# A change to a kernel

A Trainium2 kernel in raw Bass. Each change is traced through the code before it is run; then its result is given, and at the end why.

## The inputs

From the reference program:

~~~python
D_MODEL = 1024
BATCH = 1
SEQ = 256
DEPTH = 2
GRID_W = 64
CTX_LEN = 256
CHUNK = 128
Q_BLOCK = 128
ROPE_THETA = 10000.0
EPS = 1e-6
A_GROUPS = 4
A_GROUP_DIM = 128
A_WIDTH = A_GROUPS * A_GROUP_DIM
B_HEADS = 4
B_KV_HEADS = 2
B_HEAD_DIM = 128
B_Q_WIDTH = B_HEADS * B_HEAD_DIM
B_KV_WIDTH = B_KV_HEADS * B_HEAD_DIM
AB_IN_WIDTH = 2 * A_WIDTH + B_Q_WIDTH + 2 * B_KV_WIDTH
AB_OUT_WIDTH = A_WIDTH + B_Q_WIDTH
C_HEADS = 8
C_Q_RANK = 384
C_KV_RANK = 256
C_NOPE = 128
C_ROPE = 64
C_V = 128
D_FF = 2816
N_EXPERTS = 8
TOP_K = 2
D_FF_EXPERT = 3584
kernel_name = 'hybrid_gmlp_gqa_mla_moe_diffusion_trunk'
_drawn_inputs = setup_inputs
def setup_inputs(seed: int = 0) -> dict:
    key = jax.random.key(seed)
    keys = iter(jax.random.split(key, 40))
    f32 = jnp.float32
    def normal(shape, scale):
        return jax.random.normal(next(keys), shape, f32) * scale
    def gain(shape):
        return 1.0 + normal(shape, 0.02)
    ne = (DEPTH + 1) // 2
    no = DEPTH // 2
    return {
        'x': normal((BATCH, SEQ, D_MODEL), 1.0),
        'c': normal((BATCH, D_MODEL), 1.0),
        'ctx': normal((BATCH, CTX_LEN, D_MODEL), 1.0),
        'c_ctx': normal((D_MODEL,), 1.0),
        'ada_w': normal((DEPTH, D_MODEL, 6 * D_MODEL), 0.5 * D_MODEL ** -0.5),
        'ada_b': normal((DEPTH, 6 * D_MODEL), 0.02),
        'g_pre_mix': gain((DEPTH, D_MODEL)),
        'g_post_mix': gain((DEPTH, D_MODEL)),
        'g_pre_ffn': gain((DEPTH, D_MODEL)),
        'g_post_ffn': gain((DEPTH, D_MODEL)),
        'ab_w_in': normal((ne, D_MODEL, AB_IN_WIDTH), D_MODEL ** -0.5),
        'a_norm_g': gain((ne, A_WIDTH)),
        'a_ws': normal((ne, A_GROUPS, CHUNK, CHUNK), CHUNK ** -0.5),
        'a_bs': normal((ne, A_GROUPS, CHUNK), 0.02),
        'b_qnorm_g': gain((ne, B_HEAD_DIM)),
        'b_knorm_g': gain((ne, B_HEAD_DIM)),
        'ab_w_out': normal((ne, AB_OUT_WIDTH, D_MODEL), AB_OUT_WIDTH ** -0.5),
        'ffn_w_in': normal((ne, D_MODEL, 2 * D_FF), D_MODEL ** -0.5),
        'ffn_w_out': normal((ne, D_FF, D_MODEL), D_FF ** -0.5),
        'mla_w_dq': normal((no, D_MODEL, C_Q_RANK), D_MODEL ** -0.5),
        'mla_qnorm_g': gain((no, C_Q_RANK)),
        'mla_w_uq': normal((no, C_Q_RANK, C_HEADS * (C_NOPE + C_ROPE)), C_Q_RANK ** -0.5),
        'mla_w_dkv': normal((no, D_MODEL, C_KV_RANK + C_ROPE), D_MODEL ** -0.5),
        'mla_kvnorm_g': gain((no, C_KV_RANK)),
        'mla_w_ukv': normal((no, C_KV_RANK, C_HEADS * (C_NOPE + C_V)), C_KV_RANK ** -0.5),
        'mla_w_o': normal((no, C_HEADS * C_V, D_MODEL), (C_HEADS * C_V) ** -0.5),
        'moe_router': normal((no, D_MODEL, N_EXPERTS), D_MODEL ** -0.5),
        'moe_w_in': normal((no, N_EXPERTS, D_MODEL, 2 * D_FF_EXPERT), D_MODEL ** -0.5),
        'moe_w_out': normal((no, N_EXPERTS, D_FF_EXPERT, D_MODEL), D_FF_EXPERT ** -0.5),
    }
def setup_inputs(seed=0):
    import zlib
    import numpy as np
    out = dict(_drawn_inputs(seed))
    spreads = {}
    factors = {'g_pre_mix': 2.855,
     'g_post_mix': 2.866,
     'g_post_ffn': 5.996,
     'a_norm_g': 3.491,
     'a_bs': 3.044,
     'b_qnorm_g': 8.0,
     'b_knorm_g': 7.067,
     'mla_qnorm_g': 6.852,
     'mla_kvnorm_g': 3.679}
    for name, (base, spread) in spreads.items():
        noise = np.random.default_rng([zlib.crc32(name.encode()), seed]).standard_normal(out[name].shape)
        drawn = base * np.exp(spread * noise) if base else spread * noise
        out[name] = jnp.asarray(drawn.astype(out[name].dtype))
    for name, factor in factors.items():
        out[name] = (out[name] * factor).astype(out[name].dtype)
    return out
~~~

## The kernel

This version passes the check below. Parts that the changes do not touch are left out, as marked.

~~~python
from contextlib import ExitStack
import numpy as np
import concourse.bass as bass
from concourse import mybir
ALU = mybir.AluOpType
ACT = mybir.ActivationFunctionType
AXX = mybir.AxisListType.X
F32 = mybir.dt.float32
F32R = mybir.dt.float32r
BF16 = mybir.dt.bfloat16
I32 = mybir.dt.int32
U32 = mybir.dt.uint32
P = 128
D = 1024
KD = D // P
SEQ = 256
CTX = 256
NTOK = SEQ + CTX
NB = NTOK // P
LB = SEQ // P
GRID_W = 64
EPS = 1e-6
HD = 128
CROPE = 64
CQ, CKV = 384, 256
# ... lines 26 to 28 left out
UNIT = 2048
RAW = 6
SPL = 3
# ... lines 32 to 34 left out
N_ADA = 0
N_ABIN = N_ADA + 2 * 24
N_ABOUT = N_ABIN + 8
N_FIN = N_ABOUT + 4
N_FOUT = N_FIN + 22
N_MLA = N_FOUT + 11
N_MOE = N_MLA + 13
C_ID, C_TRI, C_IOTA = 0, 128, 256
C_CB, C_SB = 512, 768
C_CC, C_SC = 1024, 1152
C_SEL, C_BC, C_EPS, C_I8 = 1280, 1282, 1538, 1539
C_N = 1552
def constants():
# ... lines 48 to 52 left out
    row, col = (tok // GRID_W).astype(np.float32), (tok % GRID_W).astype(np.float32)
# ... lines 54 to 71 left out
def trunk(nc, x, c, ctx, c_ctx, ada_w, ada_b, g_pre_mix, g_post_mix, g_pre_ffn, g_post_ffn,
# ... lines 73 to 76 left out
    with es:
        def sb(name, shape, dt=F32):
            return es.enter_context(nc.sbuf_tensor(name, shape, dt))
        def sem(name):
            return es.enter_context(nc.semaphore(name))
        raw = [sb(f"raw{i}", [P, UNIT]) for i in range(RAW)]
        high = [sb(f"high{i}", [P, UNIT], F32R) for i in range(SPL)]
        low = [sb(f"low{i}", [P, UNIT], F32R) for i in range(SPL)]
        X = sb("X", [P, NB, D])
        ah = sb("ah", [P, KD * NTOK], F32R)
        al = sb("al", [P, KD * NTOK], F32R)
        tmp = sb("tmp", [P, 2 * 512])
        K = sb("K", [P, C_N])
        mixc = sb("mixc", [P, 1280])
        vec = sb("vec", [P, 64])
        modc = sb("modc", [P, 2, 2, 2, KD, 2])
        scol = sb("scol", [P, 2, 2, KD, 2])
        sc = sb("sc", [P, 160])
# ... lines 95 to 97 left out
        work = sb("work", [P, 11 * 1024])
        PS = es.enter_context(nc.psum_tensor("PS", [P, 8, 512], F32))
        gg_dram = nc.dram_tensor("gg_scratch", [6, P, D], F32).ap()
        ident = K[:, C_ID:C_ID + P]
        xn = work[:, 0:NB * D].rearrange("p (b d) -> p b d", b=NB)
        raw_loaded = [sem(f"raw_loaded{i}") for i in range(RAW)]
        high_made = sem("high_made")
        low_made = [sem(f"low_made{i}") for i in range(SPL)]
        unit_used = sem("unit_used")
        def load_unit(sp, n, src, it=0):
            if n >= RAW:
                m = makers(n)
                sp.wait_ge(low_made[n % SPL], m * ((n - RAW) // SPL + 1) + it * (2 * m))
            dst = raw[n % RAW][:, 0:src.shape[1] * src.shape[2]].rearrange("p (a n) -> p a n", a=src.shape[1])
            sp.dma_start(dst, src).then_inc(raw_loaded[n % RAW], 16)
        def split_high(act, n, it=0, width=UNIT):
            act.wait_ge(raw_loaded[n % RAW], 16 * (n // RAW + 1) + it * 16)
            if n >= SPL:
                act.wait_ge(unit_used, n - SPL + 1 + it * 6)
            act.activation(high[n % SPL][:, 0:width], raw[n % RAW][:, 0:width], ACT.Copy).then_inc(high_made, 1)
        def makers(n):
            return 2 if n % SPL == SPL - 1 else 1
        def split_low(eng, n, it, c0, c1):
            eng.wait_ge(high_made, n + 1 + it * 6)
            eng.tensor_tensor(low[n % SPL][:, c0:c1], raw[n % RAW][:, c0:c1],
                              high[n % SPL][:, c0:c1].bitcast(F32), ALU.subtract).then_inc(low_made[n % SPL], 1)
        def vector_low(dve, n, it=0, width=UNIT):
            split_low(dve, n, it, 0 if makers(n) == 1 else width // 2, width)
        def pool_low(pool, n, it=0, width=UNIT):
            split_low(pool, n, it, 0, width // 2)
        def unit_ready(pe, n, it=0):
            m = makers(n)
            pe.wait_ge(low_made[n % SPL], m * (n // SPL + 1) + it * (2 * m))
# ... lines 131 to 136 left out
        ahk = ah[:, :].rearrange("p (k t) -> p k t", k=KD)
        alk = al[:, :].rearrange("p (k t) -> p k t", k=KD)
# ... lines 139 to 161 left out
        hh = work[:, 6144:7168].rearrange("p (a n) -> p a n", a=2)
        yg = work[:, 7168:8192]
        SEL = work[:, 8192:8448].rearrange("p (b n) -> p b n", b=2)
        SELT = work[:, 8448:8704]
        RT = work[:, 8704:8768].rearrange("p (k n) -> p k n", k=KD)
        rs = work[:, 8768:9024]
        tab = work[:, 9024:9024 + 6 * (NE + 1)].rearrange("p (t b e) -> p t b e", t=3, b=LB)
        zero16 = work[:, 9216:9472].bitcast(BF16)
        anb, qgb, kgb = mixc[:, 0:512], mixc[:, 512:640], mixc[:, 640:768]
        wsT = mixc[:, 768:1280].rearrange("p (g i) -> p g i", g=4)
        XC = X[:, 2:4, :].rearrange("p b d -> p (b d)")
        sgf = tmp[:, :].rearrange("p (a n) -> p a n", a=2)
        fh = ah[:, 0:2048].rearrange("p (a t) -> p a t", a=4)
        fl = al[:, 0:2048].rearrange("p (a t) -> p a t", a=4)
        cqh, cql = (t[:, 0:768].rearrange("p (k t) -> p k t", k=3) for t in (ah, al))
        ckh, ckl = (t[:, 768:1792].rearrange("p (k t) -> p k t", k=2) for t in (ah, al))
        och, ocl = (t[:, 2048:4096].rearrange("p (k t) -> p k t", k=8) for t in (ah, al))
        xgh, xgl = (t[:, 0:1024].rearrange("p (k t) -> p k t", k=KD) for t in (ah, al))
        hth, htl = (t[:, 1024:2048].rearrange("p (a t) -> p a t", a=2) for t in (ah, al))
        s = {}
        for name in """consts_loaded pack_loaded x_loaded bias_loaded mixc_loaded gpost_loaded gg_loaded gg_stored0 gg_stored1
                rt_loaded out_stored
                pack_turned vec_ready silu_ready act_high act_ready rows_copied cols_done cols_ready
                gate_done gate_made ws_turned ws_ready dve_step
                gelu_made q_copied kv_copied gn_ms gn_root vn_ready mix_done gated cat_turned
                cat_high cat_low qk_turned qk_ready qn_ready kn_ready
                g_done u_done silu_made hid_made fd_high fd_ready
                c_copied c_turned c_scaled c_high c_ready kr_ready kr_turned kr_copied
                qr_done qr_copied qr_ready qr_turned qr_moved qn_done qn_moved kv_done kv_moved
# ... lines 191 to 222 stand in the diff
            dve.wait_ge(s["squared"], squares[2 * i] + nb)
            dve.tensor_scalar(sc[:, MS:MS + nb], sc[:, SS:SS + nb], 1.0 / D, EPS, ALU.mult, ALU.add).then_inc(s["mean_made"], 1)
# ... lines 225 to 269 stand in the diff
            dve.tensor_scalar(sc[:, MS:MS + nb], sc[:, SS:SS + nb], 1.0 / D, EPS, ALU.mult, ALU.add).then_inc(s["mean_made"], 1)
            dve.wait_ge(s["root_made"], 2 * i + 1 + 1)
# ... lines 272 to 281 stand in the diff
        PT = [[work[:, 6144:7168], work[:, 7168:8192]], [tmp[:, :], mixc[:, 0:1024]]]
        qrT = XC[:, 1024:2048].rearrange("p (h t) -> p h t", h=4)
        ATT = [dict(n=16, scale=HD ** -0.5), dict(n=16, scale=(HD + CROPE) ** -0.5)]
        MX, NBI, SUM, REC = 16, 32, 48, 64
        def att_keys(a, i):
            return (0, NTOK) if a == 1 or i < 8 else (SEQ, CTX)
        def att_pe(pe, a):
            m = att[a]
            n = ATT[a]["n"]
            def scores(i):
# ... lines 292 to 295 left out
                if a == 0:
                    h, t0 = (i // 2) % 4, (SEQ if i >= 8 else 0) + (i % 2) * P
# ... lines 298 to 303 left out
            def turn(i):
# ... lines 305 to 311 left out
                last.then_inc(m["turned"], 1)
            def values(h):
                k0, nk = att_keys(a, 2 * h)
                pe.wait_ge(m["pt"], 2 * h + 2)
                if h >= 2:
                    pe.wait_ge(m["low"], h - 1)
# ... lines 318 to 334 left out
        def att_act(act, a):
            m = att[a]
            n = ATT[a]["n"]
            def exp(i):
                nk = att_keys(a, i)[1]
                act.wait_ge(m["bias"], i + 1)
                if i >= 2:
                    act.wait_ge(m["turned"], i - 1)
                act.activation(PB[a][:, (i % 2) * 512:(i % 2) * 512 + nk], PS[:, i % 2, 0:nk], ACT.Exp,
                               bias=sc[:, NBI + i:NBI + i + 1], scale=ATT[a]["scale"],
                               accum_out=sc[:, SUM + i:SUM + i + 1]).then_inc(m["exp"], 1)
            def copy(i):
                nk = att_keys(a, i)[1]
                h = i // 2
                act.wait_ge(m["turned"], i + 1)
# ... lines 350 to 352 left out
                act.activation(pt[:, 0:nk // P, (i % 2) * P:(i % 2 + 1) * P],
                               PS[:, 2 + i % 2, 0:nk].rearrange("p (k q) -> p k q", q=P), ACT.Copy).then_inc(m["pt"], 1)
            def upper(h):
                act.wait_ge(m["o"], h + 1)
                act.activation(att_out(a, h, (ahk, och)), PS[:, 4 + h % 2, 0:256], ACT.Copy).then_inc(m["high"], 1)
# ... lines 358 to 364 left out
        def att_dve(dve, a, link):
            m = att[a]
            n = ATT[a]["n"]
            def peak(i):
# ... lines 369 to 371 left out
                dve.tensor_scalar(sc[:, NBI + i:NBI + i + 1], sc[:, MX + i:MX + i + 1], -ATT[a]["scale"], None,
                                  ALU.mult).then_inc(m["bias"], 1)
            def norm(i):
# ... lines 375 to 378 left out
                dve.tensor_scalar(p, p, sc[:, REC + i:REC + i + 1], None, ALU.mult).then_inc(m["p"], 1)
            def lower(h):
                dve.wait_ge(m["high"], h + 1)
                dve.tensor_tensor(att_out(a, h, (alk, ocl)), PS[:, 4 + h % 2, 0:256],
                                  att_out(a, h, (ahk, och)).bitcast(F32), ALU.subtract).then_inc(m["low"], 1)
# ... lines 384 to 398 left out
        MLA_W = [4 * CQ] * 2 + [4 * (CKV + CROPE)] * 2 + [1536] * 3 + [2048] * 2 + [2048] * 4
# ... lines 400 to 414 left out
        def _(sp):
            sp.dma_start(K[:, :], consts).then_inc(s["consts_loaded"], 16)
            pk = tmp[:, 0:P]
            for r, n, src in ((0, 8, c[0].rearrange("(k p) -> k p", p=P)), (8, 8, c_ctx.rearrange("(k p) -> k p", p=P)),
# ... lines 419 to 422 left out
                sp.dma_start(pk[r:r + n, :], src).then_inc(s["pack_loaded"], 16)
# ... lines 424 to 443 left out
            for j in range(9, 11):
                fin_pair(N_FIN + 2 * j, 0, j * 256)
            for j in range(11):
                load_unit(sp, N_FOUT + j, fout[:, 2 * j:2 * j + 2, :])
            for j in range(13):
                load_unit(sp, N_MLA + j, mla_src(j))
            def visit(v, e):
                wi, wo_ = rows_of(moe_w_in[0, e]), rows_of(moe_w_out[0, e])
                def up(n, it, col):
                    for j in range(4):
                        load_unit(sp, n + j, wi[:, 4 * (j % 2):4 * (j % 2) + 4, bass.ds(col + (j // 2) * D_FFE, FCH)], it)
                def down(n, it, blk):
                    for j in range(2):
                        load_unit(sp, n + j, wo_[:, bass.ds(blk + 2 * j, 2), :], it)
                up(U0, v * NCH, 0)
                with sp.Fori(0, 3) as i:
# ... lines 460 to 463 left out
            with sp.Fori(0, NE) as e:
                visit(e, e)
            sp.wait_ge(s["route_ready"], 1)
            with sp.Fori(0, NE) as e:
                n = sp.value_load(cnt[0:1, bass.ds(e, 1)], min_val=0, max_val=SEQ)
                with sp.If(n > P):
                    visit(e + NV, e)
                with sp.Else():
                    for j in range(6):
                        r = (N_MOE + j) % RAW
# ... lines 474 to 480 stand in the diff
        def _(pool):
            assert N_ADA == 0
            pool_low(pool, 2)
            pool_low(pool, 5)
# ... lines 485 to 499 stand in the diff
                    pool_low(pool, first, e * NCH + i)
                    pool_low(pool, first + 3, e * NCH + i)
            pool.wait_ge(s["route_ready"], 1)
            with pool.Fori(0, NE) as e:
                n = pool.value_load(cnt[0:1, bass.ds(e, 1)], min_val=0, max_val=SEQ)
                with pool.If(n > P):
                    with pool.Fori(0, NCH) as i:
                        pool_low(pool, first, (e + NV) * NCH + i)
                        pool_low(pool, first + 3, (e + NV) * NCH + i)
# ... lines 509 to 514 stand in the diff
                act.dma_start(X[:, 2 * b:2 * b + 2, :], src.rearrange("(b p) d -> p b d", p=P)).then_inc(s["x_loaded"], 16)
            for q in range(3):
                act.dma_start(modrows[32 * q + 4:32 * q + 5, :].rearrange("p (l a n) -> p l a n", l=2, n=512),
                              ada_b.rearrange("l (a q n) -> q l a n", q=3, n=512)[q:q + 1]).then_inc(s["bias_loaded"], 16)
            for j, g in enumerate((g_post_mix, g_post_ffn)):
                for l in range(2):
                    act.dma_start(gpost[:, 2 * j + l, :], g[l].partition_broadcast(P)).then_inc(s["gpost_loaded"], 16)
# ... lines 522 to 524 left out
            act.dma_start(work[:, 10240:10752].rearrange("p (g i) -> p g i", g=4),
# ... lines 526 to 529 left out
            act.activation(act4[:, :, 0:2], sil[:, :, :].rearrange("p s k -> p k s"), ACT.Copy).then_inc(s["act_high"], 1)
# ... lines 531 to 535 left out
            for n in range(N_ABIN, N_ABIN + 3):
# ... lines 537 to 541 left out
            for ch in range(4):
                for j in range(3 if ch == 0 else 2 * ch + 3, min(2 * ch + 5, 8)):
                    split_high(act, N_ABIN + j)
                act.wait_ge(unit_used, N_ABIN + 2 * ch + 2)
                for b in range(NB):
# ... lines 547 to 549 left out
                    else:
                        act.activation((Q, KV)[ch - 2][:, b, :], src, ACT.Copy).then_inc(s[("q_copied", "kv_copied")[ch - 2]], 1)
                if ch >= 2:
                    act.wait_ge(s["gn_ms"], ch - 1)
                    act.activation(sc[:, 96:112], sc[:, 96:112], ACT.Sqrt).then_inc(s["gn_root"], 1)
            for g in range(4):
                act.wait_ge(s["cat_turned"], g + 1)
                act.activation(ahk[:, g, :], PS[:, 2 + g % 2, :], ACT.Copy).then_inc(s["cat_high"], 1)
            for n in range(N_ABOUT, N_ABOUT + 3):
                split_high(act, n)
            for h in range(6):
                if h == 4:
                    act.wait_ge(s["gn_ms"], 3)
                    act.activation(sc[:, 96:104], sc[:, 96:104], ACT.Sqrt).then_inc(s["gn_root"], 1)
                act.wait_ge(s["qk_turned"], h + 1)
                act.activation(qT[:, h, :] if h < 4 else kT[:, h - 4, :], PS[:, 6 + h % 2, :], ACT.Copy).then_inc(s["qk_ready"], 1)
# ... lines 566 to 573 left out
            def ffn_silu(f0, it):
                if f0 % 2 == 0:
                    act.wait_ge(s["g_done"], f0 // 2 + 1 + it * 3)
                else:
                    act.wait_ge(unit_used, N_FIN + f0 + it * 6)
# ... lines 579 to 591 left out
            act.wait_ge(unit_used, N_FIN + 22)
            def hidden_high(f):
                act.wait_ge(s["hid_made"], f + 1)
                act.activation(fh[:, f % 4, :], HID[:, f, :], ACT.Copy).then_inc(s["fd_high"], 1)
# ... lines 596 to 608 left out
            act.wait_ge(unit_used, N_MLA + 2)
            for b in range(2):
                act.activation(cqn[:, b, :], PS[:, b, 0:CQ], ACT.Copy).then_inc(s["c_copied"], 1)
            act.wait_ge(unit_used, N_MLA + 4)
            for b in range(NB):
                act.activation(ckvn[:, b, :], PS[:, 2 + b, 0:CKV], ACT.Copy).then_inc(s["c_copied"], 1)
                act.activation(kr2[:, b, 0:CROPE], PS[:, 2 + b, CKV:CKV + CROPE], ACT.Copy).then_inc(s["c_copied"], 1)
# ... lines 616 to 618 left out
            act.activation(sc[:, 96:102], sc[:, 96:102], ACT.Sqrt).then_inc(s["gn_root"], 1)
            for k in range(5):
                act.wait_ge(s["c_scaled"], k + 1)
                dst = cqh[:, k, :] if k < 3 else ckh[:, k - 3, :]
                act.activation(dst, tmp[:, (k % 2) * 512:(k % 2) * 512 + (256 if k < 3 else 512)], ACT.Copy).then_inc(s["c_high"], 1)
            act.wait_ge(s["kr_turned"], 1)
            act.activation(krT, PS[:, 7, :], ACT.Copy).then_inc(s["kr_copied"], 1)
            for b in range(2):
                act.wait_ge(s["qr_done"], b + 1)
                act.activation(qrt[:, b, :], PS[:, b, :], ACT.Copy).then_inc(s["qr_copied"], 1)
            for h in range(8):
                act.wait_ge(*((s["qn_done"], h + 1) if h < 7 else (unit_used, N_MLA + 7)))
                act.activation(qnT[:, h, :], PS[:, 2 + h % 4, 0:256], ACT.Copy).then_inc(s["qn_moved"], 1)
            for n in range(N_MLA + 7, N_MLA + 9):
                split_high(act, n, 0, MLA_W[n - N_MLA])
            for p in range(4):
                act.wait_ge(s["qr_turned"], p + 1)
                act.activation(qrT[:, p, :], PS[:, 6 + p % 2, 0:256], ACT.Copy).then_inc(s["qr_moved"], 1)
            for j in range(16):
                act.wait_ge(*((s["kv_done"], j + 1) if j < 15 else (unit_used, N_MLA + 9)))
                dst = knT[:, j, :] if j < 8 else V1[:, (j - 8) // 2, ((j - 8) % 2) * 512:((j - 8) % 2 + 1) * 512]
                act.activation(dst, PS[:, j % 6, :], ACT.Copy).then_inc(s["kv_moved"], 1)
            for n in range(N_MLA + 9, N_MLA + 12):
                split_high(act, n)
            att_act(act, 1)
            act.wait_ge(att[1]["o"], 8)
            act.dma_start(GGm, gg_dram[4]).then_inc(s["gg_loaded"], 16)
            split_high(act, N_MLA + 12)
# ... lines 647 to 653 stand in the diff
            def tokens(g, hf):
                act.wait_ge(s["xg_scaled"], g * 2 + hf + 1)
                act.activation(xgh[:, 4 * hf:4 * hf + 4, :].rearrange("p k t -> p (k t)"),
                               tmp[:, hf * 512:(hf + 1) * 512], ACT.Copy).then_inc(s["xg_high"], 1)
            def visit(v, chained):
                split_high(act, U0 + 3, v * NCH)
                silu(U0 + 2, v * NCH, 0)
                def body(n, it, par):
                    for j in range(3):
                        split_high(act, n + j, it)
                    turned(it + (n - UC) // 6 + 1, 1 - par)
# ... lines 665 to 676 left out
                turned(v * NCH + NCH, 0)
# ... lines 678 to 683 left out
            def turned(count, par):
                act.wait_ge(s["ht_done"], count)
                act.activation(hth[:, par, :], PS[:, 4, :], ACT.Copy).then_inc(s["ht_high"], 1)
# ... lines 687 to 696 left out
            with act.Fori(0, NE) as e:
                n = act.value_load(cnt[0:1, bass.ds(e, 1)], min_val=0, max_val=SEQ)
# ... lines 699 to 705 left out
                with act.Else():
                    act.wait_ge(high_made, N_MOE + v * VISIT)
# ... lines 708 to 711 left out
            res_act(act, 3, lambda b: ACC[:, b, :], (s["acc_made"], 2 * NE + 2))
        @block.vector
        def _(dve):
            class Link:
                n = 0
                def __call__(self, ins):
# ... lines 718 to 727 stand in the diff
            dve.tensor_copy(vec[:, 0:57], PS[:, 7, 0:57]).then_inc(s["vec_ready"], 1)
            dve.wait_ge(s["act_high"], 1)
            dve.tensor_tensor(act4[:, :, 2:4], sil[:, :, :].rearrange("p s k -> p k s"),
                              act4[:, :, 0:2].bitcast(F32), ALU.subtract).then_inc(s["act_ready"], 1)
            def ada_chunk(q, units, col):
                dve.wait_ge(unit_used, units)
                dve.tensor_copy(modrows[32 * q:32 * q + 4, bass.ds(col, 512)], PS[0:4, q, :]).then_inc(s["rows_copied"], 1)
# ... lines 735 to 744 left out
            for l in range(2):
                for w in range(2):
                    for t in range(2):
                        for kh in range(2):
                            o = 2 * (((l * 2 + w) * 2 + t) * KD + 4 * kh)
                            last = dve.tensor_copy(modc[:, l, w, t, 4 * kh:4 * kh + 4, :].rearrange("p k s -> p (k s)"),
                                                   PS[:, 5 + row(l, 3 * w + t, 4 * kh)[0], o:o + 8])
            last.then_inc(s["cols_ready"], 1)
            dve.wait_ge(s["cols_ready"], 1)
# ... lines 754 to 760 left out
            last.then_inc(s["cols_ready"], 1)
            dve.wait_ge(s["gpost_loaded"], 64)
            for i in range(6):
# ... lines 764 to 767 left out
                dve.tensor_tensor(ggmake[:, i % 2, :], ps_rows(i % 2), gpost[:, gp, :], ALU.mult).then_inc(s["gate_made"], 1)
# ... lines 769 to 787 left out
            def mean_squares(v, groups):
# ... lines 789 to 792 left out
                dve.tensor_scalar(sc[:, 96:96 + groups], sc[:, 96:96 + groups], 1.0 / P, EPS, ALU.mult, ALU.add).then_inc(s["gn_ms"], 1)
# ... lines 794 to 803 left out
            dve.tensor_tensor(V, V, anb.unsqueeze(1).broadcast_to([P, NB, 512]), ALU.mult).then_inc(s["vn_ready"], 1)
            dve.wait_ge(s["q_copied"], NB)
# ... lines 806 to 824 left out
            for g in range(4):
                dve.wait_ge(s["cat_high"], g + 1)
                dve.tensor_tensor(alk[:, g, :], PS[:, 2 + g % 2, :], ahk[:, g, :].bitcast(F32), ALU.subtract).then_inc(s["cat_low"], 1)
            dve.wait_ge(s["kv_copied"], NB)
# ... lines 829 to 834 left out
            dve.tensor_scalar(sc[:, 96:104], sc[:, 96:104], 1.0 / P, EPS, ALU.mult, ALU.add).then_inc(s["gn_ms"], 1)
# ... lines 836 to 856 left out
            def ffn_hidden(f0, f, it):
# ... lines 858 to 860 left out
                else:
                    dve.wait_ge(unit_used, N_FIN + f0 + 1 + it * 6)
                dve.tensor_tensor(HID[:, bass.ds(f, 1), :].rearrange("p a t -> p (a t)"), sgf[:, f0 % 2, :],
                                  PS[:, 2 * (f0 % 2) + 1, :], ALU.mult).then_inc(s["hid_made"], 1)
# ... lines 865 to 874 left out
            def hidden_low(f):
                dve.wait_ge(s["fd_high"], f + 1)
                dve.tensor_tensor(fl[:, f % 4, :], HID[:, f, :], fh[:, f % 4, :].bitcast(F32), ALU.subtract).then_inc(s["fd_ready"], 1)
# ... lines 878 to 893 left out
            dve.tensor_scalar(sc[:, 98:102], sc[:, 98:102], 1.0 / CKV, EPS, ALU.mult, ALU.add).then_inc(s["gn_ms"], 1)
# ... lines 895 to 909 left out
            def c_lower(k):
# ... lines 911 to 913 left out
                dve.tensor_tensor(d, tmp[:, (k % 2) * 512:(k % 2) * 512 + w], u.bitcast(F32), ALU.subtract).then_inc(s["c_ready"], 1)
            for k in range(5):
# ... lines 916 to 919 left out
                dve.tensor_scalar(tmp[:, (k % 2) * 512:(k % 2) * 512 + w], PS[:, 6 + k % 2, 0:w], vec[:, 48 + k:49 + k], None,
                                  ALU.mult).then_inc(s["c_scaled"], 1)
# ... lines 922 to 976 left out
            def hidden(count, n, it, par):
                dve.wait_ge(s["esilu_made"], count)
                dve.wait_ge(unit_used, n + it * 6)
                dve.tensor_tensor(hh[:, par, :], sg[:, par, :], PS[:, 2 * par + 1, :], ALU.mult).then_inc(s["h_made"], 1)
            def turned(count, par):
                dve.wait_ge(s["ht_high"], count)
                dve.tensor_tensor(htl[:, par, :], PS[:, 4, :], hth[:, par, :].bitcast(F32), ALU.subtract).then_inc(s["ht_ready"], 1)
# ... lines 984 to 989 left out
            def scaled(g, hf):
# ... lines 991 to 995 left out
            def tokens(g, hf):
                dve.wait_ge(s["xg_high"], g * 2 + hf + 1)
                dve.tensor_tensor(xgl[:, 4 * hf:4 * hf + 4, :].rearrange("p k t -> p (k t)"), tmp[:, hf * 512:(hf + 1) * 512],
                                  xgh[:, 4 * hf:4 * hf + 4, :].rearrange("p k t -> p (k t)").bitcast(F32),
                                  ALU.subtract).then_inc(s["xg_ready"], 1)
            def accumulate(w):
                dve.wait_ge(s["scattered"], w + 2)
                dve.wait_ge(s["acc_made"], w + 2)
                dve.tensor_tensor(ACC.rearrange("p b n -> p (b n)"), ACC.rearrange("p b n -> p (b n)"),
                                  PS[:, 2:6, :].rearrange("p a n -> p (a n)"), ALU.add).then_inc(s["acc_made"], 1)
            def visit(v, e, chained):
# ... lines 1007 to 1034 left out
                dve.wait_ge(unit_used, N_MOE + VISIT + v * VISIT)
                dve.wait_ge(s["selt_copied"], v + 1)
                dve.tensor_scalar(yg, PS[:, 6:8, :].rearrange("p a n -> p (a n)"), gslot, None, ALU.mult).then_inc(s["y_gated"], 1)
# ... lines 1038 to 1074 left out
        def _(pe):
            pe.wait_ge(s["consts_loaded"], 16)
            pe.wait_ge(s["pack_loaded"], 16 * 7)
            pe.transpose(PS[:, 7, 0:57], tmp[0:57, 0:P], K[0:57, C_ID:C_ID + 57]).then_inc(s["pack_turned"], 1)
# ... lines 1079 to 1097 left out
            for l in range(2):
                for w in range(2):
                    for t in range(2):
                        for k in range(KD):
                            q, col = row(l, 3 * w + t, k)
                            o = 2 * (((l * 2 + w) * 2 + t) * KD + k)
                            last = pe.matmul(PS[:, 5 + q, o:o + 2], modrows[32 * q:32 * q + 5, col:col + P],
                                             K[32 * q:32 * q + 5, C_SEL:C_SEL + 2], start=True, stop=True)
            last.then_inc(s["cols_done"], 1)
            for i, (l, part, st) in enumerate(((0, 2, 0), (0, 2, 1), (0, 5, 0), (0, 5, 1), (1, 2, 0), (1, 5, 0))):
                if i >= 2:
                    pe.wait_ge(s["gate_made"], i - 1)
                for hf in range(2):
                    q, col = row(l, part, 4 * hf)
                    last = pe.matmul(PS[:, 2 * (i % 2) + hf, :], K[32 * q:32 * q + 5, C_BC + st * P:C_BC + (st + 1) * P],
                                     modrows[32 * q:32 * q + 5, col:col + 512], start=True, stop=True)
                last.then_inc(s["gate_done"], 1)
            pe.wait_ge(s["mixc_loaded"], 64)
            pe.wait_ge(s["cols_ready"], 1)
            for g in range(4):
                last = pe.transpose(PS[:, 6, g * P:(g + 1) * P], work[:, 10240 + g * P:10240 + (g + 1) * P], ident)
            last.then_inc(s["ws_turned"], 1)
# ... lines 1120 to 1126 stand in the diff
                    unit_ready(pe, u)
                    wh, wl = halves(u, 4)
                    for b in range(NB):
                        if kh == 0 and ch >= 2:
                            pe.wait_ge(s["gelu_made"], (ch - 2) * NB + b + 1)
                        for k in range(4):
                            kk = 4 * kh + k
                            last = product(pe, PS[:, (ch % 2) * 4 + b, :], ahk[:, kk, b * P:(b + 1) * P],
                                           alk[:, kk, b * P:(b + 1) * P], wh[:, k, :], wl[:, k, :],
                                           kk == 0, kk == KD - 1)
                    last.then_inc(unit_used, 1)
            pe.wait_ge(s["vn_ready"], 1)
            pe.wait_ge(s["q_copied"], NB)
            for b in range(NB):
# ... lines 1141 to 1146 left out
            pe.wait_ge(s["gated"], NB)
            for g in range(4):
                if g >= 2:
                    pe.wait_ge(s["cat_low"], g - 1)
                for b in range(NB):
                    last = pe.transpose(PS[:, 2 + g % 2, b * P:(b + 1) * P], U[:, b, g * P:(g + 1) * P], ident)
                last.then_inc(s["cat_turned"], 1)
            pe.wait_ge(s["qn_ready"], 1)
            pe.wait_ge(s["kv_copied"], NB)
            for h in range(6):
# ... lines 1157 to 1160 left out
                for b in range(NB):
                    t = Q[:, b, h * P:(h + 1) * P] if h < 4 else KV[:, b, (h - 4) * P:(h - 3) * P]
                    last = pe.transpose(PS[:, 6 + h % 2, b * P:(b + 1) * P], t, ident)
# ... lines 1164 to 1167 left out
            pe.wait_ge(att[0]["low"], 8)
            for j in range(4):
                u = N_ABOUT + j
                unit_ready(pe, u)
                wh, wl = halves(u, 2)
                for b in range(NB):
                    for k in range(2):
                        kk = 2 * j + k
                        for hf in range(2):
# ... lines 1177 to 1185 stand in the diff
                    for gu in range(2):
                        if j == 0:
                            unit_ready(pe, n + gu, it)
                        if gu == 0 and f >= 2:
                            pe.wait_ge(s["hid_made"], f - 1 + it * 6)
                        wh, wl = (t[:, :, j * P:(j + 1) * P] for t in halves(n + gu, KD))
                        for k in range(KD):
                            last = product(pe, PS[:, 2 * (f % 2) + gu, :], wh[:, k, :], wl[:, k, :], ahk[:, k, :], alk[:, k, :],
                                           k == 0, k == KD - 1)
                        last.then_inc(s[("g_done", "u_done")[gu]] if j == 0 else unit_used, 1)
            for j in range(3):
                ffn_pair(2 * j, N_FIN + 2 * j, 0)
            with pe.Fori(0, 2) as i:
                for j in range(3):
                    ffn_pair(6 + 2 * j, N_FIN + 6 + 2 * j, i)
            for j in range(9, 11):
                ffn_pair(2 * j, N_FIN + 2 * j, 0)
            pe.wait_ge(s["hid_made"], 22)
            for d in range(11):
                u = N_FOUT + d
                unit_ready(pe, u)
                wh, wl = halves(u, 2)
                for k in range(2):
                    f = 2 * d + k
                    pe.wait_ge(s["fd_ready"], f + 1)
                    for b in range(NB):
                        for hf in range(2):
# ... lines 1213 to 1221 stand in the diff
                wh, wl = halves(u, 4, MLA_W[j])
                w = CQ if j < 2 else CKV + CROPE
                for b in range(LB if j < 2 else NB):
                    for k in range(4):
                        kk = 4 * (j % 2) + k
                        last = product(pe, PS[:, b if j < 2 else 2 + b, 0:w], ahk[:, kk, b * P:(b + 1) * P],
                                       alk[:, kk, b * P:(b + 1) * P], wh[:, k, :], wl[:, k, :], kk == 0, kk == KD - 1)
# ... lines 1229 to 1231 left out
            for k in range(5):
                if k >= 2:
                    pe.wait_ge(s["c_scaled"], k - 1)
                for b in range(LB if k < 3 else NB):
                    t = cqn[:, b, k * P:(k + 1) * P] if k < 3 else ckvn[:, b, (k - 3) * P:(k - 2) * P]
                    last = pe.transpose(PS[:, 6 + k % 2, b * P:(b + 1) * P], t, ident)
                last.then_inc(s["c_turned"], 1)
            pe.wait_ge(s["c_scaled"], 4)
            for b in range(NB):
                last = pe.transpose(PS[:, 7, b * P:(b + 1) * P], kr2[:, b, :], ident)
            last.then_inc(s["kr_turned"], 1)
            for j in range(3):
                unit_ready(pe, N_MLA + 4 + j)
            pe.wait_ge(s["c_ready"], 3)
            uq = [[t.rearrange("p a (h d) -> p (a h) d", h=8) for t in halves(N_MLA + 4 + k, 1, 1536)] for k in range(3)]
            for b in range(LB):
# ... lines 1248 to 1261 left out
            pe.wait_ge(s["qr_ready"], LB)
# ... lines 1263 to 1272 left out
            ukv = [[t.rearrange("p a (h d) -> p (a h) d", h=8) for t in halves(N_MLA + 7 + k, 1)] for k in range(2)]
# ... lines 1274 to 1290 left out
            pe.wait_ge(att[1]["low"], 8)
            for j in range(4):
                u = N_MLA + 9 + j
                unit_ready(pe, u)
                wh, wl = halves(u, 2)
                for b in range(LB):
                    for k in range(2):
                        kk = 2 * j + k
                        for hf in range(2):
# ... lines 1300 to 1308 stand in the diff
                    for t in (ahk, alk):
                        last = pe.matmul(PS[:, 0, 8 * b:8 * b + 8], t[:, k, b * P:(b + 1) * P].bitcast(F32), RT[:, k, :],
                                         start=(k == 0 and t is ahk), stop=(k == KD - 1 and t is alk))
            last.then_inc(s["logits_done"], 1)
            pe.wait_ge(s["mask_made"], 1)
            mk = [tab[:, 1, b, 0:NE] for b in range(LB)]
            ones = rs[:, 64:192]
            tri = K[:, C_TRI:C_TRI + P]
# ... lines 1317 to 1322 left out
            def turn(count, par):
                pe.wait_ge(s["h_made"], count)
                for j in range(4):
                    last = pe.transpose(PS[:, 4, j * P:(j + 1) * P], hh[:, par, j * P:(j + 1) * P], ident)
# ... lines 1327 to 1399 left out
            with pe.Fori(0, NE) as e:
# ... lines 1401 to 1405 left out
                with pe.Else():
                    pe.wait_ge(unit_used, N_MOE + v * VISIT)
# ... lines 1408 to 1428 left out
~~~

## The check

Each version is built for the chip and then run in the instruction-level simulator with its race detector on. The run must end, and the outputs must be finite and agree with the reference within bounds. A version can fail by a data race, a semaphore race, a deadlock, NaN or inf, wrong values, a read of memory that it has not written, or a refusal by the build. The simulator fills memory that was never written with NaN and refuses most reads of bytes that still belong to an earlier tile.

## Change 1, to the kernel above

~~~diff
--- before.py
+++ after.py
@@ -191,32 +191,67 @@
                 logits_done route1 route_exp mask_made pos_done route_ready
                 sel_made gathered selt_done xg_scaled xg_high xg_ready selt_copied
                 esilu_made h_made ht_done ht_high ht_ready y_gated scattered acc_made
-                resid_done squared mean_made root_made""".split():
+                resid_done resid_pool y_scaled y_done squared mean_made root_made""".split():
             s[name] = sem(name)
         PRE = [(NB, 0, 0), (NB, 0, 1), (NB, 1, 0), (LB, 1, 1)]
-        pre = [{n: sem(f"pre{i}_{n}") for n in "xn turned scaled high low".split()} for i in range(4)]
+        pre = [{n: sem(f"pre{i}_{n}") for n in "xn turned scaled act_scaled high low pool_low".split()} for i in range(4)]
         RES = [(NB, 0), (NB, 2), (LB, 4), (LB, 5)]
         squares = [0]
         for i in range(4):
             squares += [squares[-1] + PRE[i][0], squares[-1] + PRE[i][0] + RES[i][0]]
         att = [{n: sem(f"att{i}_{n}") for n in "scored bias exp p turned pt o high low".split()} for i in range(2)]
         SS, MS, RSTD = 0, 4, 8
+        junk = ah[:, 3072:4096]
+        SCR = [tmp[:, 0:512], tmp[:, 512:1024], work[:, 6144:6656], work[:, 6656:7168]]
+        OLD = [0, 2, 4, 5]
+        RDONE = [0, 2, 4, 5]
+        YDONE = [0, 3, 6]
+        def x_ready(eng, i, b):
+            eng.wait_ge(s["resid_done" if b % 2 else "resid_pool"], OLD[i - 1] + b // 2 + 1)
+        def act_warm(act, col):
+            act.activation(sc[:, col:col + 1], K[:, C_EPS:C_EPS + 1], ACT.Sqrt)
         def pre_act(act, i):
+            nb, layer, place = PRE[i]
+            m = pre[i]
+            if i == 0:
+                act_warm(act, 155)
+                act.wait_ge(s["x_loaded"], 32)
+            for b in range(nb):
+                if i:
+                    x_ready(act, i, b)
+                if b:
+                    act.wait_ge(s["squared"], squares[2 * i] + b)
+                act.activation(junk, X[:, b, :], ACT.Square, accum_out=sc[:, SS + b:SS + b + 1]).then_inc(s["squared"], 1)
+            act.wait_ge(s["mean_made"], 2 * i + 1)
+            act.activation(sc[:, MS:MS + nb], sc[:, MS:MS + nb], ACT.Sqrt).then_inc(s["root_made"], 1)
+            def upper(k):
+                act.wait_ge(m["scaled"], k + 1)
+                if nb > LB:
+                    act.wait_ge(m["act_scaled"], k + 1)
+                act.activation(ahk[:, k, 0:nb * P], SCR[k % 4][:, 0:nb * P], ACT.Copy).then_inc(m["high"], 1)
+            if i == 0:
+                act.wait_ge(s["cols_ready"], 2)
+            for k in range(KD):
+                if nb > LB:
+                    act.wait_ge(m["turned"], k + 1)
+                    if k >= 4:
+                        low_ready(act, i, k - 4)
+                    act.activation(SCR[k % 4][:, SEQ:], PS[:, 4 + k % 4, 0:SEQ], ACT.Identity,
+                                   bias=modc[:, layer, place, 0, k, 1:2], scale=scol[:, layer, place, k, 1:2]).then_inc(m["act_scaled"], 1)
+                if k:
+                    upper(k - 1)
+            upper(KD - 1)
+        def low_ready(eng, i, k):
+            eng.wait_ge(pre[i]["pool_low" if k % 2 else "low"], k // 2 + 1)
+        def pre_low(eng, i, k):
             nb = PRE[i][0]
             m = pre[i]
-            if i == 0:
-                act.wait_ge(s["x_loaded"], 32)
-            else:
-                act.wait_ge(s["resid_done"], [0, 4, 8, 10][i])
-            for b in range(nb):
-                if b:
-                    act.wait_ge(s["squared"], squares[2 * i] + b)
-                act.activation(tmp[:, :], X[:, b, :], ACT.Square, accum_out=sc[:, SS + b:SS + b + 1]).then_inc(s["squared"], 1)
-            act.wait_ge(s["mean_made"], 2 * i + 1)
-            act.activation(sc[:, MS:MS + nb], sc[:, MS:MS + nb], ACT.Sqrt).then_inc(s["root_made"], 1)
-            for k in range(KD):
-                act.wait_ge(m["scaled"], k + 1)
-                act.activation(ahk[:, k, 0:nb * P], tmp[:, (k % 2) * 512:(k % 2) * 512 + nb * P], ACT.Copy).then_inc(m["high"], 1)
+            eng.wait_ge(m["high"], k + 1)
+            eng.tensor_tensor(alk[:, k, 0:nb * P], SCR[k % 4][:, 0:nb * P],
+                              ahk[:, k, 0:nb * P].bitcast(F32), ALU.subtract).then_inc(m["pool_low" if k % 2 else "low"], 1)
+        def pre_pool(pool, i):
+            for k in range(1, KD, 2):
+                pre_low(pool, i, k)
         def pre_dve(dve, i, link):
             nb, layer, place = PRE[i]
             m = pre[i]
@@ -225,45 +260,52 @@
             dve.wait_ge(s["root_made"], 2 * i + 1)
             link(dve.reciprocal(sc[:, RSTD:RSTD + nb], sc[:, MS:MS + nb]))
             for b in range(nb):
+                if i:
+                    x_ready(dve, i, b)
                 dve.tensor_scalar(xn[:, b, :], X[:, b, :], sc[:, RSTD + b:RSTD + b + 1], None, ALU.mult).then_inc(m["xn"], 1)
-            def lower(k):
-                dve.wait_ge(m["high"], k + 1)
-                dve.tensor_tensor(alk[:, k, 0:nb * P], tmp[:, (k % 2) * 512:(k % 2) * 512 + nb * P],
-                                  ahk[:, k, 0:nb * P].bitcast(F32), ALU.subtract).then_inc(m["low"], 1)
             if i == 0:
                 dve.wait_ge(s["cols_ready"], 2)
             for k in range(KD):
                 dve.wait_ge(m["turned"], k + 1)
-                if k >= 2:
-                    dve.wait_ge(m["low"], k - 1)
-                for st in range(nb // LB):
-                    last = dve.tensor_scalar(tmp[:, (k % 2) * 512 + st * SEQ:(k % 2) * 512 + (st + 1) * SEQ],
-                                             PS[:, k % 2, st * SEQ:(st + 1) * SEQ],
-                                             scol[:, layer, place, k, st:st + 1], modc[:, layer, place, 0, k, st:st + 1],
-                                             ALU.mult, ALU.add)
-                last.then_inc(m["scaled"], 1)
-                if k:
-                    lower(k - 1)
-            lower(KD - 1)
+                if k >= 4:
+                    low_ready(dve, i, k - 4)
+                dve.tensor_scalar(SCR[k % 4][:, 0:SEQ], PS[:, k % 4, 0:SEQ], scol[:, layer, place, k, 0:1],
+                                  modc[:, layer, place, 0, k, 0:1], ALU.mult, ALU.add).then_inc(m["scaled"], 1)
+                if k % 2:
+                    pre_low(dve, i, k - 1)
         def pre_pe(pe, i):
             nb = PRE[i][0]
             m = pre[i]
             pe.wait_ge(m["xn"], nb)
             for k in range(KD):
-                if k >= 2:
-                    pe.wait_ge(m["scaled"], k - 1)
+                if k >= 4:
+                    pe.wait_ge(m["scaled"], k - 3)
+                    if nb > LB:
+                        pe.wait_ge(m["act_scaled"], k - 3)
                 for b in range(nb):
-                    last = pe.transpose(PS[:, k % 2, b * P:(b + 1) * P], xn[:, b, k * P:(k + 1) * P], ident)
+                    last = pe.transpose(PS[:, 4 * (b // LB) + k % 4, (b % LB) * P:(b % LB + 1) * P], xn[:, b, k * P:(k + 1) * P], ident)
                 last.then_inc(m["turned"], 1)
+        def pre_done(pe, i):
+            for k in (KD - 2, KD - 1):
+                low_ready(pe, i, k)
         def res_act(act, i, y, done):
             nb = RES[i][0]
-            act.wait_ge(*done)
+            act_warm(act, 156 + i)
             for b in range(nb):
+                if i == 3 or b == nb - 1:
+                    act.wait_ge(*done)
+                else:
+                    act.wait_ge(s["y_done"], YDONE[i] + b + 1)
                 if b:
                     act.wait_ge(s["squared"], squares[2 * i + 1] + b)
-                act.activation(tmp[:, :], y(b), ACT.Square, accum_out=sc[:, SS + b:SS + b + 1]).then_inc(s["squared"], 1)
+                act.activation(junk, y(b), ACT.Square, accum_out=sc[:, SS + b:SS + b + 1]).then_inc(s["squared"], 1)
             act.wait_ge(s["mean_made"], 2 * i + 1 + 1)
             act.activation(sc[:, MS:MS + nb], sc[:, MS:MS + nb], ACT.Sqrt).then_inc(s["root_made"], 1)
+        YG = [tmp[:, :], work[:, 6144:7168]]
+        def res_pool(pool, i):
+            for b in range(0, RES[i][0], 2):
+                pool.wait_ge(s["y_scaled"], RDONE[i] + b // 2 + 1)
+                pool.tensor_tensor(X[:, b, :], X[:, b, :], YG[0], ALU.add).then_inc(s["resid_pool"], 1)
         def res_dve(dve, i, y, gate, link):
             nb = RES[i][0]
             dve.wait_ge(s["squared"], squares[2 * i + 1] + nb)
@@ -272,10 +314,16 @@
             link(dve.reciprocal(sc[:, RSTD:RSTD + nb], sc[:, MS:MS + nb]))
             dve.wait_ge(s["gg_loaded"], 16 * (i + 1))
             for b in range(nb):
-                link(dve.scalar_tensor_tensor(out=tmp[:, :], in0=y(b), scalar=sc[:, RSTD + b:RSTD + b + 1],
-                                              in1=gate(b), op0=ALU.mult, op1=ALU.mult))
-                dve.tensor_tensor(X[:, b, :], X[:, b, :], tmp[:, :], ALU.add).then_inc(s["resid_done"], 1)
-                link.after_resid()
+                if b >= 2 and b % 2 == 0:
+                    dve.wait_ge(s["resid_pool"], RDONE[i] + b // 2)
+                ins = dve.scalar_tensor_tensor(out=YG[b % 2], in0=y(b), scalar=sc[:, RSTD + b:RSTD + b + 1],
+                                               in1=gate(b), op0=ALU.mult, op1=ALU.mult)
+                if b % 2 == 0:
+                    ins.then_inc(s["y_scaled"], 1)
+                else:
+                    link(ins)
+                    dve.tensor_tensor(X[:, b, :], X[:, b, :], YG[1], ALU.add).then_inc(s["resid_done"], 1)
+                    dve.wait_ge(s["resid_done"], RDONE[i] + b // 2 + 1)
         def ps_rows(b):
             return PS[:, 2 * b:2 * b + 2, :].rearrange("p a n -> p (a n)")
         PB = [work[:, 4096:5120], XC[:, 0:1024]]
@@ -474,7 +522,7 @@
                         sp.wait_ge(raw_loaded[r], 16 * ((N_MOE + j) // RAW) + (e + NV) * (16 * NCH))
                         sp.sem_inc(raw_loaded[r], 16 * NCH)
             for b in range(LB):
-                sp.wait_ge(s["resid_done"], 11 + b)
+                sp.wait_ge(s["resid_done" if b % 2 else "resid_pool"], 6)
                 sp.dma_start(out[0, b * P:(b + 1) * P, :], X[:, b, :]).then_inc(s["out_stored"], 16)
             sp.wait_ge(s["out_stored"], 16 * LB)
         @block.gpsimd
@@ -485,15 +533,27 @@
             with pool.Fori(0, 7) as i:
                 pool_low(pool, 8, i)
                 pool_low(pool, 11, i)
-            for n in range(N_ABIN, N_FIN):
+            def unit(n):
                 if n % SPL == SPL - 1:
-                    pool_low(pool, n)
+                    pool_low(pool, n, 0, MLA_W[n - N_MLA] if N_MLA <= n < N_MOE else UNIT)
+            for n in range(N_ABIN, N_ABIN + 3):
+                unit(n)
+            pre_pool(pool, 0)
+            for n in range(N_ABIN + 3, N_FIN + 3):
+                unit(n)
+            res_pool(pool, 0)
+            pre_pool(pool, 1)
             with pool.Fori(0, 3) as i:
-                pool_low(pool, N_FIN + 2, i)
                 pool_low(pool, N_FIN + 5, i)
-            for n in range(N_FIN + 18, N_MOE):
-                if n % SPL == SPL - 1:
-                    pool_low(pool, n, 0, MLA_W[n - N_MLA] if n >= N_MLA else UNIT)
+                pool_low(pool, N_FIN + 8, i)
+            for n in range(N_FIN + 21, N_MLA + 3):
+                unit(n)
+            res_pool(pool, 1)
+            pre_pool(pool, 2)
+            for n in range(N_MLA + 3, N_MOE):
+                unit(n)
+            res_pool(pool, 2)
+            pre_pool(pool, 3)
             first = next(n for n in range(N_MOE, N_MOE + 3) if n % SPL == SPL - 1)
             with pool.Fori(0, NE) as e:
                 with pool.Fori(0, NCH) as i:
@@ -509,6 +569,7 @@
                 with pool.Else():
                     pool.wait_ge(low_made[SPL - 1], 2 * (first // SPL) + (e + NV) * (4 * NCH))
                     pool.sem_inc(low_made[SPL - 1], 2 * NCH)
+            res_pool(pool, 3)
         @block.scalar
         def _(act):
             for b, src in enumerate((x[0], ctx[0])):
@@ -647,7 +708,7 @@
             res_act(act, 2, ps_rows, (unit_used, N_MLA + 13))
             act.dma_start(RT, moe_router[0].rearrange("(k p) e -> p k e", p=P)).then_inc(s["rt_loaded"], 16)
             pre_act(act, 3)
-            act.wait_ge(s["resid_done"], 10)
+            act.wait_ge(s["resid_done"], 5)
             act.dma_start(GGm, gg_dram[5]).then_inc(s["gg_loaded"], 16)
             act.wait_ge(s["route1"], 1)
             act.activation(rs[:, 32:34], rs[:, 32:34], ACT.Exp).then_inc(s["route_exp"], 1)
@@ -718,10 +779,6 @@
                     ins.then_inc(s["dve_step"], 1)
                     self.n += 1
                     dve.wait_ge(s["dve_step"], self.n)
-                resid = 0
-                def after_resid(self):
-                    self.resid += 1
-                    dve.wait_ge(s["resid_done"], self.resid)
             link = Link()
             dve.wait_ge(s["pack_turned"], 1)
             dve.wait_ge(s["silu_ready"], 1)
@@ -1120,7 +1177,7 @@
             pe.wait_ge(s["gate_made"], 6)
             pre_pe(pe, 0)
             pe.wait_ge(s["ws_ready"], 1)
-            pe.wait_ge(pre[0]["low"], KD)
+            pre_done(pe, 0)
             for ch in range(4):
                 for kh in range(2):
                     u = N_ABIN + 2 * ch + kh
@@ -1177,9 +1234,11 @@
                             last = product(pe, PS[:, 2 * b + hf, :], ahk[:, kk, b * P:(b + 1) * P], alk[:, kk, b * P:(b + 1) * P],
                                            wh[:, k, hf * 512:(hf + 1) * 512], wl[:, k, hf * 512:(hf + 1) * 512],
                                            kk == 0, kk == KD - 1)
+                    if j == 3 and b < NB - 1:
+                        last.then_inc(s["y_done"], 1)
                 last.then_inc(unit_used, 1)
             pre_pe(pe, 1)
-            pe.wait_ge(pre[1]["low"], KD)
+            pre_done(pe, 1)
             def ffn_pair(f0, n, it):
                 for j in range(2):
                     f = f0 + j
@@ -1213,9 +1272,11 @@
                             last = product(pe, PS[:, 2 * b + hf, :], fh[:, f % 4, b * P:(b + 1) * P], fl[:, f % 4, b * P:(b + 1) * P],
                                            wh[:, k, hf * 512:(hf + 1) * 512], wl[:, k, hf * 512:(hf + 1) * 512],
                                            f == 0, f == 21)
+                        if f == 21 and b < NB - 1:
+                            last.then_inc(s["y_done"], 1)
                 last.then_inc(unit_used, 1)
             pre_pe(pe, 2)
-            pe.wait_ge(pre[2]["low"], KD)
+            pre_done(pe, 2)
             for j in range(4):
                 u = N_MLA + j
                 unit_ready(pe, u)
@@ -1300,9 +1361,11 @@
                             last = product(pe, PS[:, 2 * b + hf, :], och[:, kk, b * P:(b + 1) * P], ocl[:, kk, b * P:(b + 1) * P],
                                            wh[:, k, hf * 512:(hf + 1) * 512], wl[:, k, hf * 512:(hf + 1) * 512],
                                            kk == 0, kk == KD - 1)
+                    if j == 3 and b < LB - 1:
+                        last.then_inc(s["y_done"], 1)
                 last.then_inc(unit_used, 1)
             pre_pe(pe, 3)
-            pe.wait_ge(pre[3]["low"], KD)
+            pre_done(pe, 3)
             pe.wait_ge(s["rt_loaded"], 16)
             for b in range(LB):
                 for k in range(KD):
~~~

### Trace

1. Inventory, in diff order.
 - Names and helpers: adds `resid_pool`, `y_scaled`, `y_done`, `act_scaled`, `pool_low`; `junk = ah[:, 3072:4096]`; `SCR` (four 512-column scratch slots in `tmp` and `work[6144:7168]`); tables `OLD`, `RDONE`, `YDONE`; `x_ready`, `act_warm`.
 - `pre_act`/`pre_low`/`pre_pool`: ACT scales columns `SEQ:` from banks 4-7, and odd k lowering moves to Pool.
 - `pre_dve`/`pre_pe`/`pre_done`: DVE scales banks 0-3; the PE ring is four deep.
 - `res_act`: squares into `junk` and starts per block on `y_done`.
 - `res_pool`/`res_dve`: residual adds split by parity, with `YG` buffers.
 - SP output waits become 6; the Pool block gets the new phases; the ACT wait 10 becomes 5; `after_resid` goes.
 - PE: `pre_done` and three `y_done` increments in the output projections.

2. Residual counts. `RES` has 4, 4, 2, 2 blocks, so each of `resid_done` and `resid_pool` totals 2, 4, 5, 6. `x_ready` for i=1 waits 1,1,2,2; for i=2, 3,3,4,4; for i=3, 5,5. The output waits 6 on each. `act.wait_ge(s["resid_done"], 5)` follows `pre_act(3)`, whose `x_ready` and `scaled` waits already cover both blocks. These tables agree.

3. Could DVE overwrite `YG[0]` (`tmp`) while Pool still reads it? At b=2 DVE waits `resid_pool >= RDONE[i] + 1`, which Pool's b=0 add supplies. The next phase writes `SCR[0]` only after `x_ready` for b=2, or b=0 when i=3, which is Pool's last add. `YG[1]` is written and read by DVE, with `link(ins)` between and a `resid_done` wait after. Both slots are covered.

4. Normalisation ring. At k=4 DVE and ACT reuse `SCR[0]` and wait `low >= 1`; at k=5 they wait `pool_low >= 1`; at k=7, `pool_low >= 2`. k=0,2,4,6 give `low` 4 and k=1,3,5,7 give `pool_low` 4. PE at k=4 waits `scaled >= 1` and `act_scaled >= 1`, and at k=7 waits 4. Blocks 0-1 use bank k%4 and blocks 2-3 use bank 4+k%4, so DVE and ACT read different banks. `pre_done` waits `low >= 4` and `pool_low >= 4`.

5. Does this ring form a cycle? DVE at k=1 scales, then lowers k=0, needing `high >= 1`. ACT gives that after its own k=1 scaling, which needs `turned >= 2`, available without reuse. DVE at k=5 waits Pool's k=1, which needs `high >= 2`, produced by ACT during k=2. No loop appears. In the new phases Pool touches only SBUF: `SCR`, `ahk`, `alk`, `X`, `tmp`. The Trainium skill forbids GpSimd in PSUM, and no Pool operand is there.

6. Pool unit sequence. N_FIN = 60, so `unit` reaches 62. The loop over N_FIN+5 and N_FIN+8 with i=0..2 makes 65, 68, 71, 74, 77, 80. Then 81..95 gives 83, 86, 89, 92, 95, and the rest continues from N_MLA+3 = 96. The order 62, 65, ... has no gap.

7. `y_done` counts. The first projection gives 3 increments (b=0,1,2), the FFN projection 3 more at f=21, and the MLA projection 1 at j=3, b=0. Waits are 1,2,3, then 4,5,6, then 7. The last block waits `done`. Each count names the right block.

8. What do the early squares touch besides the finished PSUM rows? `ps_rows(b)` reads banks 2b and 2b+1, while PE goes on to banks 2b+2 and up, so PSUM is apart. The write is the question: `act.activation(junk, y(b), ACT.Square, ...)` writes all of `ah[:, 3072:4096]`.

9. Take i=2. The stationary data is `och`, `ah[:, 2048:4096]` as 8 slices of 256 columns. Slice 6 is columns 3584:3840 and slice 7 is 3840:4096. Both lie in `junk`. At j=3 the PE uses kk = 6 and 7: for b=0 it reads the first 128 columns of each and then does `last.then_inc(s["y_done"], 1)`, reaching 7. For b=1 it reads 3712:3840 and 3968:4096 through `och[:, kk, b * P:(b + 1) * P]`.
 ACT in `res_act(act, 2, ps_rows, (unit_used, N_MLA + 13))` with b=0, nb=2 takes the else branch, `wait_ge(y_done, 7)`, and writes `junk`. No wait covers the b=1 matmuls; the `done` wait comes only at b=1.

10. Does anything earlier on ACT hold it back? The line printed immediately before this call is `split_high(act, N_MLA + 12)`, which waits `unit_used >= N_MLA + 10`: units through N_MLA+9 only, so not the last projection unit N_MLA+12. `act_warm` touches only `sc` and `K`. The engines run independent streams ordered by semaphores, as the Trainium skill's architecture overview states. ACT's write and PE's b=1 reads of the same bytes are unordered.

11. Residual 0 has the same overlap: there `ahk` slices 6 and 7 are exactly 3072:4096, read at j=3 for b=1..3 after `y_done` reaches 1. Whether an earlier ACT `split_high` waits for `unit_used >= 60` stands in left-out lines, so that one is open. Residual 1 uses `fh`, `ah[:, 0:2048]`, which is disjoint from `junk`. The old code squared into `tmp`, after `done` for every block.

12. Other occupants of `work[6144:7168]` during pre 0 are defined in left-out lines and stay undecided.

13. Weighing: the counters and the scratch ring hold. The `junk` write against the output projection's stationary reads is unordered on every schedule in residual 2, and perhaps already in residual 0. Wrong sums could also follow, but the race detector meets the overlap first. The forecast is a data race.

Verdict before the run: it fails with a data race (chance of passing: 4 in 100).

### Result

The version failed with a data race.

~~~text
RaceCondition: Single-core race (core 0)
WRITE(ah) without proper synchronization with prior op READ(ah) which is PE instruction #3438, but this WRITE is only synchronized with PE instructions through #3433.
Prior Instruction I-7264 :  PE Matmult out=[dt.float32@PS_set+1536:[[4096, 128], [1, 512]]] in=[dt.float32r@low0_set+512:[[2048, 128], [1, 512]], dt.float32r@ah_set+3712:[[4096, 128], [1, 128]]] start_tensor_calc=False stop_tensor_calc=False tile_size=(128, 128) tile_position=(0, 0) 
Current Instruction I-1882 : ACT Activation wait:S[y_done]>=7 out=[dt.float32r@ah_set+3072:[[4096, 128], [1, 1024]], dt.float32@sc_set:[[160, 128], [1, 1]]] in=[dt.float32@PS_set:[[4096, 128], [1, 1024]], 0, 1, 0] func=ActivationFunctionType.Square  update:S[squared]++1
~~~

## Trying a fix

Step 9 found it: PE #3438 reads `ah` from column 3712 in `och` slice 6, b=1, while ACT, ordered only through #3433 by `y_done>=7`, writes 3072:4096. Residual squares need scratch without pending readers; `tmp` serves, keeping early starts, and covers residual 0's overlap from step 11.

~~~diff
--- before.py
+++ after.py
@@ -299,5 +299,5 @@
                 if b:
                     act.wait_ge(s["squared"], squares[2 * i + 1] + b)
-                act.activation(junk, y(b), ACT.Square, accum_out=sc[:, SS + b:SS + b + 1]).then_inc(s["squared"], 1)
+                act.activation(tmp[:, :], y(b), ACT.Square, accum_out=sc[:, SS + b:SS + b + 1]).then_inc(s["squared"], 1)
             act.wait_ge(s["mean_made"], 2 * i + 1 + 1)
             act.activation(sc[:, MS:MS + nb], sc[:, MS:MS + nb], ACT.Sqrt).then_inc(s["root_made"], 1)
~~~

The projections read nothing from `tmp`; its attention readers in `values` precede `y_done` on PE, and `res_dve` writes `YG[0]` only after all squares. Pool's earlier reads should be ordered through `x_ready` and `pre_done`. No count changes. `pre_act` keeps `junk`, after the projection has ended. The remaining risk is a left-out user of `tmp`, or a fault in residual 3 or the expert phase that the first race hid. Chance of passing: 85 in 100.

The patched version passed the check.

The run confirms that the kernel passes with the residual squares in `tmp`; it was not run on a chip. The patch cures the fault: the early write leaves the bytes that the later blocks' matmuls read. It gives up no overlap, since each `y_done` wait stays. Squaring after `done` would also do, but gives up the early start. The body of `values`, on which the forecast leaned, is partly left out.

## Why change 1 failed

The rule is that a wait on a per-block count orders the waiter only after the matmuls up to that block, so bytes that a later block still reads are not free. `y_done` covers the PSUM rows of a finished block, and not the stationary columns of the blocks still to come; `junk` lies over those columns.

Before the change two things protected them: the squares went to `tmp`, apart from `ah`, and they began only after `done`.

The Trainium skill's architecture overview says that the engines run in parallel unless a semaphore orders them, so a chip could load overwritten stationary data and give wrong sums. Whether it does depends on timing; not run.

The trace in hindsight. The forecast was right. Step 9 decided it, and step 10 closed the remaining escape; both hold.

Step 11 rested on left-out lines. Residual 0 is not the pair reported; a left-out `split_high` for N_FIN + 2 would wait for `unit_used` at 60 and cover it, which is likely but unseen. The patched version no longer writes `ah` in any residual square, so it lacks that possible fault.

Step 12 also rested on left-out lines. `pre_act` still squares into `junk` in the patched version, and no race there stopped it.

To carry over. When a consumer is moved from a whole-phase wait to a per-block count, check its scratch output as well as its input: list what the producer still reads for the later blocks, and compare the column ranges of every view that aliases the scratch.
